# A change to a kernel

A Trainium2 kernel in Tile for eight cores. Each change is traced through the code before it is run; then its result is given, and at the end why.

## The inputs

From the reference program:

~~~python
D_MODEL = 1024
BATCH = 1
SEQ = 2048
DEPTH = 1
HEAD_DIM = 64
D_ATTN = D_MODEL // 2
D_RWKV = D_MODEL - D_ATTN
N_Q_HEADS = D_ATTN // HEAD_DIM
N_KV_HEADS = max(1, N_Q_HEADS // 4)
Q_PER_KV = N_Q_HEADS // N_KV_HEADS
D_KV = N_KV_HEADS * HEAD_DIM
WINDOW = 128
BLOCK = 128
N_BUCKETS = 32
MAX_DISTANCE = 128
N_RWKV_HEADS = D_RWKV // HEAD_DIM
LORA_DECAY = 64
LORA_ICLR = 64
LORA_GATE = 128
RWKV_COLS = 3 * D_RWKV + LORA_DECAY + LORA_ICLR + LORA_GATE
RWKV_SPLITS = (D_RWKV, 2 * D_RWKV, 3 * D_RWKV, 3 * D_RWKV + LORA_DECAY, 3 * D_RWKV + LORA_DECAY + LORA_ICLR)
D_IN = D_ATTN + 2 * D_KV + RWKV_COLS
D_FF = 4 * D_MODEL
CONV_WIDTH = 3
NORM_EPS = 1e-6
GN_EPS = 64e-5
NEG_INF = -1e30
kernel_name = "hymba_swa_sink_rwkv7_convffn_sandwich"
_drawn_inputs = setup_float32
def setup_float32(seed: int = 0) -> dict:
    key = jax.random.key(0)
    ks = jax.random.split(key, 24)
    L = DEPTH
    nrm = lambda k, shape, s: jax.random.normal(k, shape, jnp.float32) * s
    return {
        "x": jax.random.normal(ks[0], (BATCH, SEQ, D_MODEL), jnp.float32),
        "norm_mix_pre": 1.0 + nrm(ks[1], (L, D_MODEL), 0.02),
        "norm_mix_post": 1.0 + nrm(ks[2], (L, D_MODEL), 0.02),
        "norm_ffn_pre": 1.0 + nrm(ks[3], (L, D_MODEL), 0.02),
        "norm_ffn_post": 1.0 + nrm(ks[4], (L, D_MODEL), 0.02),
        "w_in": nrm(ks[5], (L, D_MODEL, D_IN), D_MODEL ** -0.5),
        "rel_bias": nrm(ks[6], (N_BUCKETS, N_Q_HEADS), 0.5),
        "sinks": nrm(ks[7], (L, N_Q_HEADS), 0.5),
        "rwkv_shift_mix": jax.random.uniform(ks[8], (L, RWKV_COLS), jnp.float32),
        "w0": jax.random.uniform(ks[9], (L, D_RWKV), jnp.float32, -5.0, 0.0),
        "w_decay_up": nrm(ks[10], (L, LORA_DECAY, D_RWKV), 0.5 * LORA_DECAY ** -0.5),
        "a0": nrm(ks[11], (L, D_RWKV), 0.1),
        "w_iclr_up": nrm(ks[12], (L, LORA_ICLR, D_RWKV), 0.5 * LORA_ICLR ** -0.5),
        "w_gate_up": nrm(ks[13], (L, LORA_GATE, D_RWKV), LORA_GATE ** -0.5),
        "k_k": 0.85 + nrm(ks[14], (L, D_RWKV), 0.05),
        "k_a": 1.0 + nrm(ks[15], (L, D_RWKV), 0.05),
        "r_k": nrm(ks[16], (L, N_RWKV_HEADS, HEAD_DIM), 0.1),
        "ln_x_g": 1.0 + nrm(ks[17], (L, D_RWKV), 0.02),
        "ln_x_b": nrm(ks[18], (L, D_RWKV), 0.02),
        "w_out": nrm(ks[19], (L, D_MODEL, D_MODEL), D_MODEL ** -0.5),
        "w_ffn_up": nrm(ks[20], (L, D_MODEL, 2 * D_FF), D_MODEL ** -0.5),
        "conv_w": nrm(ks[21], (L, CONV_WIDTH, 2 * D_FF), CONV_WIDTH ** -0.5),
        "conv_b": nrm(ks[22], (L, 2 * D_FF), 0.02),
        "w_ffn_down": nrm(ks[23], (L, D_FF, D_MODEL), D_FF ** -0.5),
    }
def setup_float32(seed=0):
    import zlib
    import numpy as np
    out = dict(_drawn_inputs(seed))
    spreads = {}
    factors = {'norm_mix_post': 3.38,
     'norm_ffn_pre': 3.603,
     'norm_ffn_post': 17.528,
     'sinks': 43.048,
     'ln_x_g': 3.685,
     'ln_x_b': 3.771,
     'conv_b': 3.479}
    for name, (base, spread) in spreads.items():
        noise = np.random.default_rng([zlib.crc32(name.encode()), seed]).standard_normal(out[name].shape)
        drawn = base * np.exp(spread * noise) if base else spread * noise
        out[name] = __import__('jax').numpy.asarray(drawn.astype(out[name].dtype))
    for name, factor in factors.items():
        out[name] = (out[name] * factor).astype(out[name].dtype)
    return out
def setup_inputs():
    return {k: jnp.asarray(v).astype(jnp.bfloat16) for k, v in setup_float32(0).items()}
~~~

## The kernel

This version passes the check below. Parts that the changes do not touch are left out, as marked.

~~~python
import numpy as np
import concourse.bass as bass
import concourse.tile as tile
from concourse import mybir
BF = mybir.dt.bfloat16
F32 = mybir.dt.float32
AF = mybir.ActivationFunctionType
ALU = mybir.AluOpType
AX = mybir.AxisListType
GROUP = [list(range(8))]
KAPPA = float(np.exp(-0.5))
NEG = -1e30
def input_shard_spec():
    return {}
def _constants():
    ident = np.eye(128, dtype=np.float32)
    bones = np.kron(np.eye(2), np.ones((64, 64))).astype(np.float32)
    center = ident - bones / 64.0
    i = np.arange(64)
    strict_u = np.tile((i[:, None] < i[None, :]).astype(np.float32), (2, 1))
    incl_u = np.tile((i[:, None] <= i[None, :]).astype(np.float32), (2, 1))
    strict_l = np.tile((i[:, None] > i[None, :]).astype(np.float32), (2, 1))
    eye2 = np.tile(np.eye(64, dtype=np.float32), (2, 1))
    return np.concatenate([ident, bones, bones / 64.0, center, strict_u, incl_u, -strict_l, eye2, -strict_u, -incl_u], axis=1)
# ... lines 25 to 38 left out
def kernel(tc, ins, outs):
# ... lines 40 to 50 left out
    scratch = nc.dram_tensor("bias_scratch", (128 * 3072 + 3072,), BF)
    pid = nc.partition_id()
    W = lambda n: ins[n][0]
    x_all = ins["x"][0]
    from contextlib import ExitStack
    with ExitStack() as top:
        P = top.enter_context
        per = P(tc.tile_pool(name="per", bufs=1))
        ring = P(tc.tile_pool(name="ring", bufs=2))
        psum = P(tc.tile_pool(name="psum", bufs=5, space=bass.MemoryType.PSUM))
        uid = [0]
        def T(pool, shape, dt, name):
            return pool.tile(shape, dt, name=name, tag=name)
# ... lines 64 to 66 left out
        def table(name):
            pl = nc.scalar.preload_act_table_set(name)
            for a in acts:
                tc.add_manual_dep(pl.ins, a.ins.name, order, reason="table set")
            acts.clear()
            loaded[0] = pl
        def act_fn(o_, i_, func, **kw):
            a = nc.scalar.activation(o_, i_, func, **kw)
            tc.add_manual_dep(a.ins, loaded[0].ins.name, order, reason="table set")
            acts.append(a)
        def PS(shape, dt=F32):
            uid[0] += 1
            return psum.tile(shape, dt, name="ps%d" % uid[0], tag="ps")
        def PA(shape, dt=F32):
            uid[0] += 1
            return psum.tile(shape, dt, name="pa%d" % uid[0], tag="pa", bufs=3)
# ... lines 83 to 88 left out
        ident = sl["ident"]
# ... lines 90 to 93 left out
        x2 = T(per, [128, 2, 1024], BF, "x2")
# ... lines 95 to 99 left out
        mx = mixctx.enter_context(tc.tile_pool(name="mx", bufs=1))
        mx2 = mixctx.enter_context(tc.tile_pool(name="mx2", bufs=2))
        s1ctx = ExitStack()
        s1 = s1ctx.enter_context(tc.tile_pool(name="s1", bufs=1))
        x_halo = s1.tile([128, 1024], BF, name="x_halo", tag="tC")
# ... lines 105 to 116 left out
        def load_row(eng, n):
            r0, k = rows[n]
            src = ins[n][0]
            if n == "r_k":
                src = src.rearrange("(a b) d -> a (b d)", b=2)
            else:
                src = src.rearrange("(n p) -> n p", p=128)
            eng.dma_start(prow[r0:r0 + k, :], src)
# ... lines 125 to 130 left out
        w_rv = ring.tile([128, 8, 512], BF, name="w_rv", tag="wu")
        w_att = T(mx, [128, 8, 768], BF, "w_att")
        w_in_src = W("w_in").rearrange("(k p) n -> p k n", p=128)
        def load_w(c0, c1):
            d0 = c0 if c0 < 1024 else c0 - 512
            nc.sync.dma_start(w_rw[:, :, d0:d0 + c1 - c0], w_in_src[:, :, 768 + c0:768 + c1])
# ... lines 137 to 175 left out
        def rsqrt_mean(pool, ss, scale, name, n=1):
            lg = pool.tile([128, n], F32, name=name + "l", tag="rsl", bufs=4)
            rs = pool.tile([128, n], F32, name=name + "r", tag="rsr", bufs=4)
            act_fn(lg[:], ss, AF.Ln, bias=epsn[:, 0:1], scale=scale)
            act_fn(rs[:], lg[:], AF.Exp, scale=-0.5)
            return rs
        MIX, W0, A0, KK, KA, RK, LG, LB, NM, NF = 0, 14, 18, 22, 26, 30, 34, 38, 42, 50
        hT = T(mx, [128, 8, 384], BF, "hT")
        def norm_t(src, dst, gain0, flag=None, after=None):
            junk = mx2.tile([128, 1024], BF, name="h", tag="h")
            ss = mx2.tile([128, 1], F32, name="ss", tag="ss")
            sq_ = nc.scalar.activation(junk[:], src, AF.Square, accum_out=ss[:])
            if after is not None:
                tc.add_manual_dep(sq_.ins, after.ins.name, order, reason="both row scales first")
            rs = rsqrt_mean(mx2, ss[:], 1.0 / 1024, "n")
            dg = mx2.tile([128, 128], BF, name="dg", tag="dg")
# ... lines 192 to 210 left out
        pp = PA([128, 64], BF)
        nc.tensor.transpose(pp[:, 0:58], prow[:], ident[0:58, 0:58])
        nc.vector.tensor_copy(par[:, 0:58], pp[:, 0:58])
        pcf = T(mx, [128, 2], F32, "pcf")
# ... lines 215 to 218 left out
        omm = T(mx, [128, 14], F32, "omm")
        nc.vector.tensor_scalar(omm[:], par[:, MIX:MIX + 14], -1.0, 1.0, ALU.mult, ALU.add)
        oka = T(s1, [128, 4], F32, "oka")
        nc.vector.tensor_scalar(oka[:], par[:, KA:KA + 4], -1.0, 1.0, ALU.mult, ALU.add)
        brk = T(mx, [128, 4, 128], BF, "brk")
        for p in range(4):
            nc.vector.tensor_scalar(brk[:, p], sl["bones"], par[:, RK + p:RK + p + 1], None, ALU.mult)
        table("sigmoid_and_others")
        def shift_mm(m):
            ps = (PA if 8 <= m < 11 else PS)([128, 257])
            w, c = (w_rv, m - 8) if 8 <= m < 12 else (w_rw, m if m < 8 else m - 4)
            for k in range(8):
                nc.tensor.matmul(ps[:], w[:, k, c * 128:(c + 1) * 128], hT[:, k, 127:384], start=(k == 0), stop=(k == 7))
            return ps
        def shift_scale(m, ps, eng=None):
            tmp = mx2.tile([128, 256], F32, name="shtmp", tag="shtmp")
            if eng is None:
                nc.scalar.activation(tmp[:], ps[:, 1:257], AF.Identity, scale=omm[:, m:m + 1])
            else:
                eng.tensor_scalar(tmp[:], ps[:, 1:257], omm[:, m:m + 1], None, ALU.mult)
            return tmp
        def shift_mix(m, ps, dst, eng=None, tmp=None):
            if tmp is None:
                tmp = shift_scale(m, ps, eng)
            nc.vector.scalar_tensor_tensor(dst, ps[:, 0:256], par[:, MIX + m:MIX + m + 1], tmp[:], ALU.mult, ALU.add)
        def shifted(m, dst):
            shift_mix(m, shift_mm(m), dst)
        def query_mm(j, ps=None, ks=range(8)):
            if ps is None:
                ps = PS([128, 256])
            for k in ks:
                nc.tensor.matmul(ps[:], w_att[:, k, j * 128:(j + 1) * 128], hT[:, k, 128:384], start=(k == 0), stop=(k == 7))
            return ps
        def query_out(j, ps):
            nc.scalar.activation(qz[0:64, j, 0, :], ps[0:64, :], AF.Identity, scale=0.125)
            nc.scalar.activation(qz[64:128, j, 1, :], ps[64:128, :], AF.Identity, scale=0.125)
        f2 = lambda t: t.rearrange("p a b -> p (a b)")
        v16 = lambda t: t[:].rearrange("p a (c b) -> p (a c) b", b=64)
        H = lambda hp: slice(hp * 64, hp * 64 + 64)
# ... lines 258 to 269 left out
        sqk = s1.tile([128, 4, 256], BF, name="sqk", tag="tB")
        rn = s1.tile([128, 4, 256], BF, name="rn", tag="tC")
        kp = T(s1, [128, 4, 256], BF, "kp")
        PP = T(s1, [128, 16, 65], BF, "PP")
        Pi = T(s1, [128, 16, 64], BF, "Pi")
        PT = T(mx, [128, 16], F32, "PT")
        nc.gpsimd.memset(PP[:, :, 0:1], 1.0)
        def keys(p):
            shifted(4 + p, kT[:, p])
            nc.vector.tensor_scalar(kkr[:, p], kT[:, p], par[:, KK + p:KK + p + 1], None, ALU.mult)
        def low_rank(p):
            ps = PS([128, 2, 256])
            nc.tensor.matmul(ps[:, 0], wdp[:, p * 128:(p + 1) * 128], L1[:], start=True, stop=True)
            nc.tensor.matmul(ps[:, 1], wap[:, p * 128:(p + 1) * 128], L1[:], start=True, stop=True)
            act_fn(thw[:, p], ps[:, 0], AF.Sigmoid, bias=par[:, W0 + p:W0 + p + 1])
            act_fn(tha[:, p], ps[:, 1], AF.Sigmoid, bias=par[:, A0 + p:A0 + p + 1])
        def decay(p):
            nc.vector.tensor_tensor_scan(cs[:, p * 256:(p + 1) * 256], f2(seg16[:])[:, 0:256], thw[:, p], 0.0, ALU.mult, ALU.add)
        def sq_keys(q):
            nc.vector.tensor_tensor(sqk[:, 2 * q:2 * q + 2], kkr[:, 2 * q:2 * q + 2], kkr[:, 2 * q:2 * q + 2], ALU.mult)
# ... lines 290 to 310 left out
        def key_norm(q):
            ps = PA([128, 512])
            nc.tensor.matmul(ps[:], sl["bones"], f2(sqk[:, 2 * q:2 * q + 2]), start=True, stop=True)
            lgt = T(s1, [128, 512], F32, "lgt%d" % q)
            nc.vector.tensor_scalar(lgt[:], ps[:], 1e-24, None, ALU.max)
            lgts.append(lgt)
        def key_rsqrt(q):
            act_fn(lgts[q][:], lgts[q][:], AF.Ln, scale=float(2.0 ** 20))
            act_fn(f2(rn[:, 2 * q:2 * q + 2]), lgts[q][:], AF.Exp, scale=-0.5, bias=epsn[:, 2:3])
        Bt = T(mx, [128, 16, 64], BF, "Bt")
        Kt = T(mx, [128, 16, 64], BF, "Kt")
        AR = T(mx, [128, 4, 2, 2, 128], BF, "AR")
# ... lines 323 to 342 left out
        nc.gpsimd.tensor_tensor(kp[:], tha[:], bc4(par[:, KA:KA + 4]), ALU.mult)
        nc.gpsimd.tensor_tensor(kp[:], kp[:], bc4(oka[:]), ALU.add)
        nc.gpsimd.tensor_tensor(kp[:], kp[:], kT[:], ALU.mult)
        nc.gpsimd.tensor_tensor(Kt[:], v16(kp), Pi[:], ALU.mult)
# ... lines 347 to 365 left out
        def bias_rows():
            ps = PA([8, 384])
            nc.tensor.matmul(ps[:], rb[:], oh[:], start=True, stop=True)
            nc.vector.tensor_tensor(brow[:], ps[:], ohn[:], ALU.add)
            nc.sync.dma_start(bass.AP(scratch, 0, [[384, 8], [3072, 128], [1, 384]]), brow[:].unsqueeze(1).broadcast_to([8, 128, 384]))
            nc.sync.dma_start(bias1[:], bass.AP(scratch, 127, [[3071, 128], [384, 8], [1, 256]]))
        def conv_params():
            cp_ = PA([128, 256], BF)
            for j in range(2):
                nc.tensor.transpose(cp_[:, j * 128:(j + 1) * 128], crow[:, j, :], ident)
            nc.vector.tensor_copy(cpar[:], cp_[:])
        XA = [T(mx, [128, 2, 4, 128], BF, "XA%d" % c) for c in range(2)]
# ... lines 378 to 384 left out
        def key_mm(g, ps, ks):
            for k in ks:
                nc.tensor.matmul(ps[:], wkd[:, k, g].rearrange("p a d -> p (a d)"), hT[:, k, :], start=(k == 0), stop=(k == 7))
        def key_out(g, ps):
            nc.scalar.copy(akT[:, g], ps[:])
        def value_proj(t):
            ps = PA([128, 128])
            for k in range(8):
                nc.tensor.matmul(ps[:], hT[:, k, t * 128:(t + 1) * 128], w_att[:, k, 640:768], start=(k == 0), stop=(k == 7))
            return lambda: nc.scalar.copy(avt[:, t].rearrange("p (g a d) -> p g a d", g=2, a=2), ps[:].rearrange("p (g d) -> p g d", g=2).unsqueeze(2).broadcast_to([128, 2, 2, 64]))
        soft, spsum, vtile = {}, {}, {}
        def score(b, j, pool):
            ps = pool([128, 2, 256])
            for g in range(2):
                nc.tensor.matmul(ps[:, g], qz[:, j, g, b * 128:(b + 1) * 128], akT[:, j // 2, b * 128:b * 128 + 256], start=True, stop=False)
                nc.tensor.matmul(ps[:, g], ident, bias1[:, j * 2 + g, :], start=False, stop=(b == 1))
                if b == 0:
                    nc.tensor.matmul(ps[:, g, 0:128], ident, pcn[:], start=False, stop=True)
            spsum[b, j] = ps
        def softmax(b, j):
            if j == 0:
                soft[b] = [T(s2, [128, 8, 256], BF, "Pm%d" % b)] + [T(s2, [128, 8], F32, "%s%d" % (n, b)) for n in ("mm", "nm", "sm", "sk")]
            Pm, mm, nm, sm, sk = soft[b]
            ps = spsum[b, j]
            h2_ = slice(j * 2, j * 2 + 2)
            nc.vector.tensor_reduce(mm[:, h2_], ps[:], AX.X, ALU.max)
            nc.vector.tensor_tensor(mm[:, h2_], mm[:, h2_], sinks[:, h2_], ALU.max)
            nc.vector.tensor_scalar(nm[:, h2_], mm[:, h2_], -1.0, None, ALU.mult)
            for g in range(2):
                i = j * 2 + g
                act_fn(Pm[:, i], ps[:, g], AF.Exp, bias=nm[:, i:i + 1], accum_out=sm[:, i:i + 1])
        def sinks_of(b):
            Pm, mm, nm, sm, sk = soft[b]
            nc.vector.tensor_tensor(sk[:], nm[:], sinks[:], ALU.add)
            act_fn(sk[:], sk[:], AF.Exp)
        def sums(b):
            Pm, mm, nm, sm, sk = soft[b]
            nc.vector.tensor_tensor(sm[:], sm[:], sk[:], ALU.add)
            nc.vector.reciprocal(sm[:], sm[:])
        def normalise(b):
            Pm, mm, nm, sm, sk = soft[b]
            nc.gpsimd.tensor_tensor(Pm[:, 5:8], Pm[:, 5:8], sm[:, 5:8].unsqueeze(2).broadcast_to([128, 3, 256]), ALU.mult)
            for i in range(5):
                nc.vector.tensor_scalar(Pm[:, i], Pm[:, i], sm[:, i:i + 1], None, ALU.mult)
        def turn(b, g):
            tp = PA([128, 2, 4, 128], BF)
            for kb in range(2):
                for j in range(4):
                    nc.tensor.transpose(tp[:, kb, j, :], soft[b][0][:, g * 4 + j, kb * 128:(kb + 1) * 128], ident)
            ptb = mx2.tile([128, 2, 512], BF, name="ptb", tag="ptb")
            (nc.vector.tensor_copy if g else nc.scalar.copy)(ptb[:], tp[:].rearrange("p a b c -> p a (b c)"))
            vtile[b, g] = ptb
        def values(b, g):
            ptb = vtile[b, g]
            ps = PA([128, 512])
            for kb in range(2):
                nc.tensor.matmul(ps[:], avt[:, b + kb, g * 128:(g + 1) * 128], ptb[:, kb], start=(kb == 0), stop=(kb == 1))
            for hp in range(2):
                (nc.vector.tensor_copy if g else nc.scalar.copy)(attnT[H(hp), 2 * g:2 * g + 2, b * 128:(b + 1) * 128], ps[H(hp), :].rearrange("p (j h q) -> p j h q", j=2, h=2)[:, :, hp])
        def warm(n):
            ps = PS([128, 512])
            for _ in range(n):
                nc.tensor.matmul(ps[:], ident, cst[:, 0:512], start=True, stop=True)
        def gate_rows():
            for q in range(2):
                ps = PA([128, 2, 256])
                for i in range(2):
                    p = q * 2 + i
                    nc.tensor.matmul(ps[:, i], wgp[:, p * 128:(p + 1) * 128], L2[:], start=True, stop=True)
                nc.scalar.copy(gate[:, q * 2:q * 2 + 2], ps[:])
            nc.gpsimd.tensor_tensor(vT[:], vT[:], gate[:], ALU.mult)
            nc.gpsimd.tensor_tensor(G1[:], gate[:], bc4(par[:, LG:LG + 4]), ALU.mult)
            nc.gpsimd.tensor_tensor(G2[:], gate[:], bc4(par[:, LB:LB + 4]), ALU.mult)
        def bonus(q):
            ps = PS([128, 512])
            for i in range(2):
                nc.tensor.matmul(ps[:, i * 256:(i + 1) * 256], brk[:, 2 * q + i], rk[:, 2 * q + i], start=True, stop=True)
            def out_part():
                bt = mx2.tile([128, 512], BF, name="bt", tag="ob")
                g2 = f2(G2[:, 2 * q:2 * q + 2])
                nc.vector.tensor_tensor(bt[:], ps[:], f2(vT[:, 2 * q:2 * q + 2]), ALU.mult)
                nc.vector.tensor_tensor(g2, g2, bt[:], ALU.add)
            return out_part
        def go(w, n=1):
            for _ in range(n):
                next(w, None)
        s1ctx.close()
        s2ctx = ExitStack()
        s2 = s2ctx.enter_context(tc.tile_pool(name="s2", bufs=1, reuse_waits="tile"))
        attnT = T(s2, [128, 4, 256], BF, "attnT")
        groups = [(cj, hp) for cj in range(2) for hp in range(2)]
        LQb, LQk, Ln_, WY = {}, {}, {}, {}
        nmask = sl["nmask"].unsqueeze(1).broadcast_to([128, 4, 128])
        mask2 = cst[:, 512:640].unsqueeze(1).broadcast_to([128, 4, 128])
        wo_a = T(s2, [128, 4, 1024], BF, "wo_a")
        wo_r = T(s2, [128, 4, 1024], BF, "wo_r")
        nc.sync.dma_start(wo_a[:], W("w_out")[0:512].rearrange("(j p) n -> p j n", p=128))
        nc.sync.dma_start(wo_r[:], W("w_out")[512:1024].rearrange("(j p) n -> p j n", p=128))
        e4 = sl["eye2"].unsqueeze(1).broadcast_to([128, 4, 64])
        cur = {}
        cs_ = lambda cp: slice(cp * 64, cp * 64 + 64)
        def chunk_systems(g):
            cj, hp = g
# ... lines 488 to 494 left out
            for p in range(4):
                for cp in range(2):
                    nc.tensor.matmul(bps[H(cp), p, :], Bt[H(hp), p * 4 + cj * 2 + cp, :], AR[H(hp), p, cj, :, cs_(cp)], start=True, stop=True)
            LQb[g] = T(s2, [128, 4, 128], BF, "LQb%d%d" % g)
            Ln_[g] = T(s2, [128, 4, 64], BF, "Ln%d%d" % g)
            nc.vector.tensor_tensor(Ln_[g][:], lps[:], sl["sl"].unsqueeze(1).broadcast_to([128, 4, 64]), ALU.mult)
            nc.vector.tensor_tensor(LQb[g][:], bps[:], nmask, ALU.mult)
        def key_systems(g):
            cj, hp = g
            kps = PS([128, 4, 128])
            for p in range(4):
                for cp in range(2):
                    nc.tensor.matmul(kps[H(cp), p, :], Kt[H(hp), p * 4 + cj * 2 + cp, :], AR[H(hp), p, cj, :, cs_(cp)], start=True, stop=True)
            LQk[g] = T(s2, [128, 4, 128], BF, "LQk%d%d" % g)
            nc.scalar.copy(LQk[g][:], kps[:])
            nc.gpsimd.tensor_tensor(LQk[g][:], LQk[g][:], mask2, ALU.mult)
        def inverse_start(g):
            pq = s2.tile([128, 2, 4, 64], BF, name="pq%d%d" % g, tag="pq%d%d" % g, bufs=2)
            nc.gpsimd.tensor_tensor(pq[:, 1], LQb[g][:, :, 0:64], e4, ALU.add)
            cur[g] = (Ln_[g], LQb[g][:, :, 0:64], None, pq)
        def square(g, it):
            pn, pt, both, nt = cur[g]
            pw = None
            if it < 5:
# ... lines 519 to 525 left out
                pw = s2.tile([128, 4, 64], BF, name="pw%d%d" % g, tag="pw%d%d" % g, bufs=2)
# ... lines 527 to 536 left out
            else:
                pq = s2.tile([128, 2, 4, 64], BF, name="pq%d%d" % g, tag="pq%d%d" % g, bufs=2)
            if it < 4:
                (nc.vector.tensor_copy if g[1] else nc.scalar.copy)(pq[:, 0], ps[:, :, 0])
            if it > 0:
                nc.vector.tensor_tensor(pq[:, 1], ps[:, :, 1], nt[:, 1], ALU.add)
            cur[g] = (pw, pq[:, 0], pq, pq)
        def token_major(src_of, dst, how):
            ps = PA([128, 4, 128], F32 if how == "center" else BF)
            for p in range(4):
                if how == "center":
                    nc.tensor.matmul(ps[:, p, :], src_of(p), sl["center"], start=True, stop=True)
                else:
                    nc.tensor.transpose(ps[:, p, :], src_of(p), ident)
            if how == "center":
                nc.scalar.copy(dst, ps[:])
            elif how == "negate":
                nc.vector.tensor_scalar(dst, ps[:], -1.0, None, ALU.mult)
            else:
                nc.vector.tensor_copy(dst, ps[:])
        ch = lambda t, cj: (lambda p: t[:, p * 4 + cj * 2:p * 4 + cj * 2 + 2, :].rearrange("q a b -> q (a b)"))
        def a_values(g):
            cj, hp = g
            ps = PS([128, 4, 64])
            for p in range(4):
                for cp in range(2):
                    s = H(cp)
                    nc.tensor.matmul(ps[s, p, :], LQk[g][s, p, 0:64], Vtk[s, cj, p, H(hp)], start=True, stop=True)
            nc.scalar.copy(XA[cj][:, hp, :, 64:128], ps[:])
        def weave_copies():
            for cj in range(2):
# ... lines 568 to 570 left out
                yield
                ps = PA([128, 4, 128], BF)
                for p in range(4):
                    nc.tensor.transpose(ps[:, p, :], AR[:, p, cj, 0], ident)
                nc.vector.tensor_copy(XA[cj][:, :, :, 0:64].rearrange("q h p k -> q p h k"), ps[:].rearrange("q p (h k) -> q p h k", h=2))
                yield
# ... lines 577 to 580 left out
        for i, g in enumerate(groups):
            chunk_systems(g)
            inverse_start(g)
            if i == 1:
                k0 = PS([128, 384])
                key_mm(0, k0, range(4))
            elif i == 2:
                key_mm(0, k0, range(4, 8))
                key_out(0, k0)
        for it in range(6):
# ... lines 591 to 598 left out
            if it == 0:
                q2 = PA([128, 256])
                query_mm(2, q2)
                for g in groups:
                    key_systems(g)
                q3 = PA([128, 256])
                query_mm(3, q3)
                bias_rows()
                query_out(2, q2)
                query_out(3, q3)
            elif it == 2:
                go(wcopy, 1)
            elif it == 4:
                value_proj(1)()
            elif it == 5:
                gate_rows()
                value_proj(2)()
        for g in groups:
            cj, hp = g
            ws = PS([128, 4, 128])
            for p in range(4):
                for cp in range(2):
                    s = H(cp)
                    nc.tensor.matmul(ws[s, p, :], cur[g][3][s, 1, p, :], XA[cj][s, hp, p, :], start=True, stop=True)
            WY[g] = T(s2, [128, 4, 128], BF, "WY%d%d" % g)
            if hp:
                nc.scalar.copy(WY[g][:], ws[:])
            else:
                nc.vector.tensor_copy(WY[g][:], ws[:])
        U, QT, EZs = {}, {}, {}
        Q2 = T(s2, [128, 4, 256], BF, "Q2")
        Oloc = T(s2, [128, 4, 256], F32, "Oloc")
        PTv = PT[:].rearrange("q (p c) -> q p c", p=4)
        ARc = lambda c: AR[:, :, c // 2, 1, (c % 2) * 64:(c % 2) * 64 + 64]
        scaled = lambda o_, i_, c, n: nc.vector.tensor_tensor(o_, i_, PTv[:, :, c:c + 1].broadcast_to([128, 4, n]), ALU.mult)
        def transition(c):
            cj, cp = c // 2, c % 2
            s = H(cp)
            ds = PS([128, 4, 128])
            for p in range(4):
                for hp in range(2):
                    g, h = (cj, hp), H(hp)
                    b_ = Btk[s, cj, p, h]
                    w_ = WY[g][s, p, 0:64]
                    nc.tensor.matmul(ds[h, p, 0:64], b_ if c == 0 else w_, w_ if c == 0 else b_, start=True, stop=False)
                    nc.tensor.matmul(ds[h, p, 0:64], sl["eye2"][s], sl["eye2"][s], start=False, stop=True)
                    nc.tensor.matmul(ds[h, p, 64:128], b_, WY[g][s, p, 64:128], start=True, stop=False)
                    nc.tensor.matmul(ds[h, p, 64:128], Ktk[s, cj, p, h], Vtk[s, cj, p, h], start=False, stop=True)
            if c == 0:
                EZs[1] = T(s2, [128, 4, 128], BF, "EZ1")
                scaled(EZs[1][:], ds[:], 0, 128)
            else:
                U[c] = T(s2, [128, 4, 128], BF, "U%d" % c)
                nc.scalar.copy(U[c][:], ds[:])
        def step(c):
            es = PS([128, 4, 128])
            for p in range(4):
                for hp in range(2):
                    h = H(hp)
                    nc.tensor.matmul(es[h, p, :], U[c][h, p, 0:64], EZs[c][h, p, :], start=True, stop=False)
                    nc.tensor.matmul(es[h, p, 64:128], ident[h, h], U[c][h, p, 64:128], start=False, stop=True)
            return es
        def unit_ops(c):
            cj, cp = c // 2, c % 2
            s = H(cp)
            qs, os_ = PS([128, 4, 64]), PS([128, 4, 64])
            for p in range(4):
                for hp in range(2):
                    g = (cj, hp)
                    h = H(hp)
                    Wm, Ym = WY[g][s, p, 0:64], WY[g][s, p, 64:128]
                    nc.tensor.matmul(qs[h, p, :], Wm, LQb[g][s, p, 64:128], start=True, stop=True)
                    nc.tensor.matmul(os_[h, p, :], Ym, LQb[g][s, p, 64:128], start=True, stop=False)
                    nc.tensor.matmul(os_[h, p, :], Vtk[s, cj, p, h], LQk[g][s, p, 64:128], start=False, stop=True)
            def out_part():
                if c == 0:
                    nc.vector.tensor_tensor(Q2[:, :, 0:64], qs[:], ARc(0), ALU.add)
                else:
                    QT[c] = T(s2, [128, 4, 64], BF, "QT%d" % c)
                    nc.vector.tensor_tensor(QT[c][:], qs[:], ARc(c), ALU.add)
                nc.scalar.copy(Oloc[:, :, c * 64:(c + 1) * 64], os_[:])
            return out_part
        def outputs(c):
            EZ = EZs[c]
            qs, os_ = PS([128, 4, 64]), PS([128, 4, 64])
            for p in range(4):
                for hp in range(2):
                    h = H(hp)
                    nc.tensor.matmul(qs[h, p, 0:64], EZ[h, p, 0:64], QT[c][h, p, :], start=True, stop=True)
                    nc.tensor.matmul(os_[h, p, :], EZ[h, p, 64:128], QT[c][h, p, :], start=True, stop=True)
            def out_part():
                nc.scalar.copy(Q2[:, :, c * 64:(c + 1) * 64], qs[:])
                ol = Oloc[:, :, c * 64:(c + 1) * 64]
                nc.vector.tensor_tensor(ol, os_[:], ol, ALU.add)
            return out_part
        send = T(s2, [128, 4, 128], BF, "send")
        transition(0)
        transition(1)
        transition(2)
        for c in range(1, 4):
            es = step(c)
            if c < 3:
                EZs[c + 1] = T(s2, [128, 4, 128], BF, "EZ%d" % (c + 1))
                scaled(EZs[c + 1][:], es[:], c, 128)
                if c == 1:
                    transition(3)
                    k1 = PA([128, 384])
                else:
                    key_mm(1, k1, range(2))
            else:
                ee = T(s2, [128, 4, 64], BF, "EE")
                scaled(ee[:], es[:, :, 0:64], c, 64)
                scaled(send[:, :, 64:128], es[:, :, 64:128], c, 64)
                key_mm(1, k1, range(2, 4))
                et = PS([128, 4, 64])
                for p in range(4):
                    for hp in range(2):
                        h = H(hp)
                        nc.tensor.matmul(et[h, p, :], ee[h, p, :], ident[h, h], start=True, stop=True)
                nc.vector.tensor_copy(send[:, :, 0:64], et[:])
        every = T(s2, [128, 8, 512], BF, "every")
        Zall = T(s2, [128, 8, 256], BF, "Zall")
        zv = Zall[:].rearrange("q r (p b) -> q r p b", p=4)
        nc.gpsimd.memset(Zall[:, 0], 0.0)
        with tc.collective(replica_groups=GROUP, shared_outs=[every[:]], sems=1) as cc:
            (recv,) = cc.sems
            inc = cc.remote_dma_broadcast_einops(every[:], send[:].rearrange("p a b -> p (a b)"), remote_sem=recv, repeat="R p f -> S p R f")
            score(1, 0, PA)
            key_mm(1, k1, range(4, 8))
            key_out(1, k1)
            score(1, 1, PA)
            unit_ops(1)()
            softmax(1, 0)
            unit_ops(2)()
            softmax(1, 1)
            later = unit_ops(3)
            cc.wait_inc(recv, inc, acquire=[every[:]])
        ev = every[:].rearrange("q r (p b) -> q r p b", p=4)
        nc.vector.tensor_copy(zv[:, 1], ev[:, 0, :, 64:128])
        for j in range(1, 7):
            zs = PS([128, 4, 64])
            for p in range(4):
                for hp in range(2):
                    h = H(hp)
                    nc.tensor.matmul(zs[h, p, :], ev[h, j, p, 0:64], zv[h, j, p, :], start=True, stop=True)
            nc.vector.tensor_tensor(zv[:, j + 1], zs[:], ev[:, j, :, 64:128], ALU.add)
            later()
            if j < 4:
                later = outputs(j)
            elif j < 6:
                later = bonus(j - 4)
            else:
                score(1, 2, PA)
        Z0 = T(s2, [128, 4, 64], BF, "Z0")
        nc.vector.tensor_copy(Z0[:].rearrange("p a b -> p (a b)"), Zall[:, bass.ds(pid, 1), :].rearrange("p a b -> p (a b)"))
        unit0 = unit_ops(0)
        softmax(1, 2)
        unit0()
        rwT = T(s2, [128, 4, 256], BF, "rwT")
        gn = []
        for q in range(2):
            ps = PS([128, 2, 256])
            for i in range(2):
                p = q * 2 + i
                for hp in range(2):
                    h = H(hp)
                    nc.tensor.matmul(ps[h, i, :], Z0[h, p, :], Q2[h, p, :], start=True, stop=True)
            ob = mx2.tile([128, 512], BF, name="ob", tag="ob")
            nc.vector.tensor_tensor(ob[:], ps[:].rearrange("p a b -> p (a b)"), f2(Oloc[:, 2 * q:2 * q + 2]), ALU.add)
            gn.append(ob)
        score(1, 3, PA)
        vss = []
        for q in range(2):
            sqo = mx2.tile([128, 512], BF, name="sqo", tag="sqo")
            nc.scalar.activation(sqo[:], gn[q][:], AF.Square)
            vs = PS([128, 512])
            nc.tensor.matmul(vs[:], sl["bmean"], sqo[:], start=True, stop=True)
            vss.append(vs)
        score(0, 0, PS)
        score(0, 1, PS)
        mos = {t: [None, None] for t in range(2)}
        def half_out(t, lhs, w, first):
            for hf in range(2):
                if first:
                    mos[t][hf] = PS([128, 512])
                for j in range(4):
                    nc.tensor.matmul(mos[t][hf][:], lhs[:, j, t * 128:(t + 1) * 128], w[:, j, hf * 512:(hf + 1) * 512], start=(first and j == 0), stop=(not first and j == 3))
        rgs = []
        for q in range(2):
            lg = mx2.tile([128, 512], F32, name="lgg", tag="lgg")
            act_fn(lg[:], vss[q][:], AF.Ln, bias=epsn[:, 1:2])
            rg = mx2.tile([128, 512], BF, name="rg", tag="rg")
            act_fn(rg[:], lg[:], AF.Exp, scale=-0.5)
            nc.vector.tensor_tensor(gn[q][:], gn[q][:], f2(G1[:, 2 * q:2 * q + 2]), ALU.mult)
            rgs.append(rg)
        softmax(1, 3)
        for q in range(2):
            nc.vector.tensor_tensor(rgs[q][:], rgs[q][:], gn[q][:], ALU.mult)
            nc.vector.tensor_tensor(f2(rwT[:, 2 * q:2 * q + 2]), rgs[q][:], f2(G2[:, 2 * q:2 * q + 2]), ALU.add)
        sinks_of(1)
        score(0, 2, PS)
        sums(1)
        normalise(1)
        softmax(0, 0)
        half_out(1, rwT, wo_r, True)
        score(0, 3, PA)
        softmax(0, 1)
        turn(1, 0)
        turn(1, 1)
        softmax(0, 2)
        half_out(0, rwT, wo_r, True)
        softmax(0, 3)
        sinks_of(0)
        values(1, 0)
        values(1, 1)
        sums(0)
        normalise(0)
        value_proj(0)()
        conv_params()
        def split_squares(parts, out_name, then=None):
            ssp = mx2.tile([128, 2], F32, name="ssp", tag="ssp", bufs=4)
            b0 = mx2.tile([128, 1], F32, name="b0", tag="sst", bufs=4)
            for hf, src in enumerate(parts):
                sqm = mx2.tile([128, 512], BF, name="sqm", tag="sqo")
                nc.scalar.activation(sqm[:], src, AF.Square, accum_out=ssp[:, hf:hf + 1])
                if hf == 0:
                    nc.vector.tensor_scalar(b0[:], ssp[:, 0:1], 1.0 / 1024, 1e-6, ALU.mult, ALU.add)
                if then is not None:
                    then(hf)
            return ssp, b0, out_name
        def row_scale(parts):
            ssp, b0, out_name = parts
            lg = mx2.tile([128, 1], F32, name=out_name + "l", tag="rsl", bufs=4)
            rs = mx2.tile([128, 1], F32, name=out_name + "r", tag="rsr", bufs=4)
            act_fn(lg[:], ssp[:, 1:2], AF.Ln, bias=b0[:], scale=1.0 / 1024)
            act_fn(rs[:], lg[:], AF.Exp, scale=-0.5)
            return rs
        halves = (slice(0, 512), slice(512, 1024))
        mgs = {}
        def gained(t):
            def f(hf):
                mgs[t, hf] = mx2.tile([128, 512], BF, name="xt", tag=("rg" if hf else "ob"))
                nc.vector.tensor_tensor(mgs[t, hf][:], mos[t][hf][:], gpost[:, halves[hf]], ALU.mult)
            return f
        def residual(t, rs, hf):
            f = halves[hf]
            nc.vector.scalar_tensor_tensor(x2[:, t, f], mgs[t, hf][:], rs[:], x_own[:, t, f], ALU.mult, ALU.add)
        half_out(1, attnT, wo_a, False)
        turn(0, 0)
        turn(0, 1)
        p1 = split_squares([m[:] for m in mos[1]], "m1", gained(1))
        m1 = row_scale(p1)
        values(0, 0)
        values(0, 1)
# ... lines 853 to 855 left out
        wus = W("w_ffn_up").rearrange("(k p) n -> p k n", p=128)
        wu = []
        def up_chunk(i, pool, n):
            w = pool.tile([128, 8, 2, 256], BF, name="wu%d" % i, tag="wu", bufs=n)
            for gv in range(2):
                nc.sync.dma_start(w[:, :, gv, :], wus[:, :, gv * 4096 + i * 256:gv * 4096 + (i + 1) * 256])
            wu.append(w)
        for i in range(2):
            up_chunk(i, ring, 2)
        def up_mm(ps, f, gv, c0, c1):
            for k in range(8):
                nc.tensor.matmul(ps[:, c0:c1], wu[f // 2][:, k, gv, (f % 2) * 128:(f % 2) * 128 + 128], hT2[:, k, c0:c1], start=(k == 0), stop=(k == 7))
        ups = {}
        def spread(t, dg):
            for q in range(2):
                tp = PA([128, 4, 128])
                for k in range(4):
                    nc.tensor.matmul(tp[:, k, :], x2[:, t, (q * 4 + k) * 128:(q * 4 + k + 1) * 128], dg[:], start=True, stop=True)
                g = par[:, NF + q * 4:NF + q * 4 + 4].unsqueeze(2)
                nc.vector.tensor_tensor(hT2[:, q * 4:q * 4 + 4, 2 + t * 128:130 + t * 128], tp[:], g.broadcast_to([128, 4, 128]), ALU.mult)
        def first_half(i):
            ups[i] = (PA if i == 5 else PS)([128, 258])
            up_mm(ups[i], i // 2, i % 2, 130, 258)
        dgs = {t: mx2.tile([128, 128], BF, name="dg", tag="dg") for t in (1, 0)}
        n1 = row_scale(split_squares([x2[:, 1, f] for f in halves], "n1"))
        nc.vector.tensor_scalar(dgs[1][:], ident, n1[:], None, ALU.mult)
        p0 = split_squares([m[:] for m in mos[0]], "m0", gained(0))
        m0 = row_scale(p0)
        warm(5)
        residual(0, m0, 0)
        residual(0, m0, 1)
        p0 = split_squares([x2[:, 0, f] for f in halves], "n0")
        spread(1, dgs[1])
        n0 = row_scale(p0)
        halo = T(s2, [128, 8, 2], BF, "halo")
        nc.vector.tensor_copy(halo[:], hT2[:, :, 256:258])
        hall = T(s2, [128, 8, 16], BF, "hall")
        ccx = ExitStack()
        cc = ccx.enter_context(tc.collective(replica_groups=GROUP, shared_outs=[hall[:]], sems=1))
        (recv,) = cc.sems
        inc = cc.remote_dma_broadcast_einops(hall[:], f2(halo[:]), remote_sem=recv, repeat="R p f -> S p R f")
        nc.vector.tensor_scalar(dgs[0][:], ident, n0[:], None, ALU.mult)
        warm(4)
        for i in range(2):
            first_half(i)
        spread(0, dgs[0])
        for i in range(2, 6):
            first_half(i)
        table("gelu_apprx_tanh_and_others")
        cc.wait_inc(recv, inc, acquire=[hall[:]])
        ccx.close()
        nc.vector.tensor_scalar(hT2[:, :, 0:2], hall[:, bass.ds((pid + 7) % 8, 1), :].rearrange("p a (k c) -> p (a k) c", c=2), pcf[:, 0:1], None, ALU.mult)
        byhand.close()
        s2ctx.close()
        mixctx.close()
        ff = P(tc.tile_pool(name="ff", bufs=1))
        ff2 = P(tc.tile_pool(name="ff2", bufs=2))
        for i in range(2, 16):
            up_chunk(i, ff, 3)
        wds = W("w_ffn_down").rearrange("(c f p) n -> c p f n", p=128, f=4)
        wd = []
        for i in range(8):
            w = T(ff, [128, 4, 1024], BF, "wd%d" % i)
            nc.sync.dma_start(w[:], wds[i])
            wd.append(w)
        act = T(ff, [128, 32, 256], BF, "act")
        for f in range(32):
            ys = []
            for gv in range(2):
                m = gv * 32 + f
                if 2 * f + gv in ups:
# ... lines 927 to 931 left out
                y = ff2.tile([128, 256], F32, name="y%d" % gv, tag="y%d" % gv, bufs=3)
                nc.scalar.activation(y[:], ps[:, 2:258], AF.Identity, scale=cpar[:, 128 + m:129 + m], bias=cpar[:, 192 + m:193 + m])
                nc.vector.scalar_tensor_tensor(y[:], ps[:, 1:257], cpar[:, 64 + m:65 + m], y[:], ALU.mult, ALU.add)
                yb = ff2.tile([128, 256], F32 if gv == 0 else BF, name="yb%d" % gv, tag="yb%d" % gv, bufs=3)
                nc.vector.scalar_tensor_tensor(yb[:], ps[:, 0:256], cpar[:, m:m + 1], y[:], ALU.mult, ALU.add)
                ys.append(yb)
            ga = ff2.tile([128, 256], BF, name="ga", tag="ga", bufs=3)
# ... lines 939 to 941 left out
        for t in range(2):
            fo = [PS([128, 512]) for _ in range(2)]
            ssp = ff2.tile([128, 2], F32, name="fssp", tag="fssp")
            mg = T(ff, [128, 1024], BF, "mg%d" % t)
            for hf in range(2):
                fs = slice(hf * 512, (hf + 1) * 512)
                for f in range(32):
                    nc.tensor.matmul(fo[hf][:], act[:, f, t * 128:(t + 1) * 128], wd[f // 4][:, f % 4, fs], start=(f == 0), stop=(f == 31))
                sqm = ff2.tile([128, 512], BF, name="fsq", tag="fsq")
                nc.scalar.activation(sqm[:], fo[hf][:], AF.Square, accum_out=ssp[:, hf:hf + 1])
                if hf == 0:
                    b0 = ff2.tile([128, 1], F32, name="fb0", tag="fb0")
                    nc.vector.tensor_scalar(b0[:], ssp[:, 0:1], 1.0 / 1024, 1e-6, ALU.mult, ALU.add)
                nc.vector.tensor_tensor(mg[:, fs], fo[hf][:], gpost2[:, fs], ALU.mult)
            lg = ff2.tile([128, 1], F32, name="flg", tag="flg")
            rs = ff2.tile([128, 1], F32, name="frs", tag="frs")
            act_fn(lg[:], ssp[:, 1:2], AF.Ln, bias=b0[:], scale=1.0 / 1024)
            act_fn(rs[:], lg[:], AF.Exp, scale=-0.5)
            ob = [T(ff, [128, 256], BF, "outb%d%d" % (t, i)) for i in range(4)]
            rv = [T(ff, [128, 8, 256], BF, "rv%d%d" % (t, i)) for i in range(4)]
            ov = out[0].rearrange("(r t p) f -> t p r f", t=2, p=128)[t]
            for i in range(4):
                fs = slice(i * 256, (i + 1) * 256)
                nc.vector.scalar_tensor_tensor(ob[i][:], mg[:, fs], rs[:], x2[:, t, fs], ALU.mult, ALU.add)
            with tc.collective(replica_groups=GROUP, shared_outs=[r[:] for r in rv], sems=4) as cc:
                incs = [cc.remote_dma_broadcast_einops(rv[i][:], ob[i][:], remote_sem=cc.sems[i], repeat="R p f -> S p R f") for i in range(4)]
                for i in range(4):
                    cc.wait_inc(cc.sems[i], incs[i], acquire=[rv[i][:]])
                    nc.sync.dma_start(ov[:, :, i * 256:(i + 1) * 256], rv[i][:])
~~~

## The check

Each version is built for the chip and then run in the instruction-level simulator with its race detector on. The run must end, and the outputs must be finite and agree with the reference within bounds. A version can fail by a data race, a semaphore race, a deadlock, NaN or inf, wrong values, a read of memory that it has not written, or a refusal by the build. The simulator fills memory that was never written with NaN and refuses most reads of bytes that still belong to an earlier tile. Tile gives a tile its slot at its first write; tiles of one tag take their slots in the order in which the code first writes them, while other ready work may be reordered; a deadlock over slots is found when the kernel is built. The race detector takes semaphore waits and drains, with what follows from them, as order. Queue order serves between TensorE's matmuls and transposes, except in the row-tile case below; on another engine it does not order a compute instruction's write after an earlier compute instruction's read, whatever the distance. It also counts as data races, when nothing orders them, two engines on one PSUM bank and 32-partition quadrant, reads included; two matmuls from different row tiles of one tiling mode into one bank and quadrant; and two Pool instructions in which different Q7 cores both read or both write the same 16 partitions, the cores being counted from each operand's start partition. A wait on an engine's compute instruction covers its earlier compute instructions. Most reads of SBUF or PSUM bytes last written under another tensor's name are refused, padding included.

## Change 1, to the kernel above

~~~diff
--- before.py
+++ after.py
@@ -726,11 +726,12 @@
             score(1, 0, PA)
             key_mm(1, k1, range(4, 8))
             key_out(1, k1)
+            softmax(1, 0)
             score(1, 1, PA)
-            unit_ops(1)()
-            softmax(1, 0)
+            u1 = unit_ops(1)
+            softmax(1, 1)
+            u1()
             unit_ops(2)()
-            softmax(1, 1)
             later = unit_ops(3)
             cc.wait_inc(recv, inc, acquire=[every[:]])
         ev = every[:].rearrange("q r (p b) -> q r p b", p=4)
@@ -742,18 +743,18 @@
                     h = H(hp)
                     nc.tensor.matmul(zs[h, p, :], ev[h, j, p, 0:64], zv[h, j, p, :], start=True, stop=True)
             nc.vector.tensor_tensor(zv[:, j + 1], zs[:], ev[:, j, :, 64:128], ALU.add)
+            if j == 6:
+                Z0 = T(s2, [128, 4, 64], BF, "Z0")
+                nc.vector.tensor_copy(Z0[:].rearrange("p a b -> p (a b)"), Zall[:, bass.ds(pid, 1), :].rearrange("p a b -> p (a b)"))
             later()
             if j < 4:
                 later = outputs(j)
+            elif j < 5:
+                later = unit_ops(0)
             elif j < 6:
-                later = bonus(j - 4)
+                later = bonus(0)
             else:
-                score(1, 2, PA)
-        Z0 = T(s2, [128, 4, 64], BF, "Z0")
-        nc.vector.tensor_copy(Z0[:].rearrange("p a b -> p (a b)"), Zall[:, bass.ds(pid, 1), :].rearrange("p a b -> p (a b)"))
-        unit0 = unit_ops(0)
-        softmax(1, 2)
-        unit0()
+                later = bonus(1)
         rwT = T(s2, [128, 4, 256], BF, "rwT")
         gn = []
         for q in range(2):
@@ -766,7 +767,8 @@
             ob = mx2.tile([128, 512], BF, name="ob", tag="ob")
             nc.vector.tensor_tensor(ob[:], ps[:].rearrange("p a b -> p (a b)"), f2(Oloc[:, 2 * q:2 * q + 2]), ALU.add)
             gn.append(ob)
-        score(1, 3, PA)
+        score(1, 2, PA)
+        later()
         vss = []
         for q in range(2):
             sqo = mx2.tile([128, 512], BF, name="sqo", tag="sqo")
@@ -774,6 +776,7 @@
             vs = PS([128, 512])
             nc.tensor.matmul(vs[:], sl["bmean"], sqo[:], start=True, stop=True)
             vss.append(vs)
+        score(1, 3, PA)
         score(0, 0, PS)
         score(0, 1, PS)
         mos = {t: [None, None] for t in range(2)}
@@ -791,11 +794,12 @@
             act_fn(rg[:], lg[:], AF.Exp, scale=-0.5)
             nc.vector.tensor_tensor(gn[q][:], gn[q][:], f2(G1[:, 2 * q:2 * q + 2]), ALU.mult)
             rgs.append(rg)
+        softmax(1, 2)
         softmax(1, 3)
+        sinks_of(1)
         for q in range(2):
             nc.vector.tensor_tensor(rgs[q][:], rgs[q][:], gn[q][:], ALU.mult)
             nc.vector.tensor_tensor(f2(rwT[:, 2 * q:2 * q + 2]), rgs[q][:], f2(G2[:, 2 * q:2 * q + 2]), ALU.add)
-        sinks_of(1)
         score(0, 2, PS)
         sums(1)
         normalise(1)
@@ -815,17 +819,21 @@
         normalise(0)
         value_proj(0)()
         conv_params()
-        def split_squares(parts, out_name, then=None):
-            ssp = mx2.tile([128, 2], F32, name="ssp", tag="ssp", bufs=4)
-            b0 = mx2.tile([128, 1], F32, name="b0", tag="sst", bufs=4)
+        def sq_half(name, st, hf, src, then=None):
+            if st is None:
+                st = (mx2.tile([128, 2], F32, name="ssp", tag="ssp", bufs=4), mx2.tile([128, 1], F32, name="b0", tag="sst", bufs=4), name)
+            sqm = mx2.tile([128, 512], BF, name="sqm", tag="sqo")
+            nc.scalar.activation(sqm[:], src, AF.Square, accum_out=st[0][:, hf:hf + 1])
+            if hf == 0:
+                nc.vector.tensor_scalar(st[1][:], st[0][:, 0:1], 1.0 / 1024, 1e-6, ALU.mult, ALU.add)
+            if then is not None:
+                then(hf)
+            return st
+        def split_squares(parts, name, then=None):
+            st = None
             for hf, src in enumerate(parts):
-                sqm = mx2.tile([128, 512], BF, name="sqm", tag="sqo")
-                nc.scalar.activation(sqm[:], src, AF.Square, accum_out=ssp[:, hf:hf + 1])
-                if hf == 0:
-                    nc.vector.tensor_scalar(b0[:], ssp[:, 0:1], 1.0 / 1024, 1e-6, ALU.mult, ALU.add)
-                if then is not None:
-                    then(hf)
-            return ssp, b0, out_name
+                st = sq_half(name, st, hf, src, then)
+            return st
         def row_scale(parts):
             ssp, b0, out_name = parts
             lg = mx2.tile([128, 1], F32, name=out_name + "l", tag="rsl", bufs=4)
@@ -877,16 +885,21 @@
             ups[i] = (PA if i == 5 else PS)([128, 258])
             up_mm(ups[i], i // 2, i % 2, 130, 258)
         dgs = {t: mx2.tile([128, 128], BF, name="dg", tag="dg") for t in (1, 0)}
-        n1 = row_scale(split_squares([x2[:, 1, f] for f in halves], "n1"))
+        g0 = gained(0)
+        s1_ = sq_half("n1", None, 0, x2[:, 1, halves[0]])
+        s0_ = sq_half("m0", None, 0, mos[0][0][:], g0)
+        sq_half("n1", s1_, 1, x2[:, 1, halves[1]])
+        n1 = row_scale(s1_)
         nc.vector.tensor_scalar(dgs[1][:], ident, n1[:], None, ALU.mult)
-        p0 = split_squares([m[:] for m in mos[0]], "m0", gained(0))
-        m0 = row_scale(p0)
+        sq_half("m0", s0_, 1, mos[0][1][:], g0)
+        m0 = row_scale(s0_)
         warm(5)
         residual(0, m0, 0)
         residual(0, m0, 1)
         p0 = split_squares([x2[:, 0, f] for f in halves], "n0")
         spread(1, dgs[1])
         n0 = row_scale(p0)
+        nc.vector.tensor_scalar(dgs[0][:], ident, n0[:], None, ALU.mult)
         halo = T(s2, [128, 8, 2], BF, "halo")
         nc.vector.tensor_copy(halo[:], hT2[:, :, 256:258])
         hall = T(s2, [128, 8, 16], BF, "hall")
@@ -894,12 +907,9 @@
         cc = ccx.enter_context(tc.collective(replica_groups=GROUP, shared_outs=[hall[:]], sems=1))
         (recv,) = cc.sems
         inc = cc.remote_dma_broadcast_einops(hall[:], f2(halo[:]), remote_sem=recv, repeat="R p f -> S p R f")
-        nc.vector.tensor_scalar(dgs[0][:], ident, n0[:], None, ALU.mult)
         warm(4)
-        for i in range(2):
-            first_half(i)
         spread(0, dgs[0])
-        for i in range(2, 6):
+        for i in range(5):
             first_half(i)
         table("gelu_apprx_tanh_and_others")
         cc.wait_inc(recv, inc, acquire=[hall[:]])
~~~

### Trace

1. The hunks, in order.
 - Collective block: `softmax(1, 0)` moves above `score(1, 1, PA)`, and `softmax(1, 1)` moves between `unit_ops(1)` and its out part `u1()`. Touches tags ps, pa, Pm1, QT1 and QT2.
 - Prefix loop: `Z0` is built at j == 6 before `later()`. `unit_ops(0)` is issued at j = 4, `bonus(0)` at j = 5, `bonus(1)` at j = 6.
 - After the `gn` loop: `score(1, 2, PA)`, then `later()`, which is the out part of `bonus(1)`. Touches tag ob.
 - `score(1, 3, PA)` moves behind the `vss` loop.
 - `softmax(1, 2)` moves to just before `softmax(1, 3)`, and `sinks_of(1)` moves ahead of the rwT loop.
 - `split_squares` is split through `sq_half`; tags ssp, sst, sqo.
 - n1 and m0 squares are interleaved with `g0 = gained(0)`.
 - `dgs[0]` moves ahead of the halo collective; `spread(0)` comes before the first halves, of which only five remain.

2. Collective block. `softmax(1, 0)` allocates `soft[1]` under `j == 0`, and `softmax(1, 1)` still follows it. The pa tiles are k1, score(1,0) and score(1,1): three tiles for `bufs=3`, with k1 read by `key_out(1, k1)`. `score(1, 1)` uses `akT[:, 0]`, since `j // 2` is 0, already written by `key_out(0, k0)`. For ps, unit_ops(1) takes two and unit_ops(2) two more; `u1()` is written before the latter and needs only its own banks and ARc(1). No reader there waits on a later tile. The block closes.

3. Prefix loop by hand.
 - j = 1: zs takes one ps slot beside unit 3's two; `later()` writes QT[3] and Oloc chunk 3; `outputs(1)` takes two.
 - j = 4: zs, then the out part of `outputs(3)`, then unit_ops(0) takes two.
 - j = 5: zs, then unit 0's out part writes `Q2[:, :, 0:64]` and `Oloc[:, :, 0:64]`; `bonus(0)` takes one.
 - j = 6: zs, `zv[:, 7]`, Z0, the out part of `bonus(0)`, then `bonus(1)` takes one.

 At most three ps tiles are needed together. Is any Q2 chunk unwritten at the gn matmuls? Chunks 1, 2 and 3 are written at j = 2, 3 and 4, chunk 0 at j = 5. All four exist first. QT[3] is written at j = 1, and `outputs(3)` reads it after its issue at j = 3.

4. Z0 reads `Zall[:, bass.ds(pid, 1), :]`. Row 0 is the memset, row 1 the copy, and rows 2 to 7 come from j = 1 to 6. The copy is written after the j = 6 add, so every value of pid finds its row written. All these writers precede it in the code, so Tile's dependency covers them; same tensor name.

5. Tag ob, mx2 with `bufs=2`. Former first writes: bt0, bt1, ob0, ob1. Now: bt0, ob0, ob1, bt1. Both ob tiles live until `rgs[q][:], rgs[q][:], gn[q][:]`, which stands later in the code than bt1's first write. Question: does this lock the build?
 - bt0 is in slot A and is released after its G2 add. ob0 takes B and ob1 takes A (or the reverse). bt1 must wait for the release of ob0 or ob1.
 - ob0's last accessor needs rg[0], from lgg, from vs0, from sqo0, from ob0; plus `gn[0] * G1`. None reads G2, bt1 or bonus(1)'s bank.
 - Does bonus(1)'s held ps tile starve that chain? The ps order is bonus(1), gn ps0, gn ps1, vs0, vs1: exactly five for `bufs=5`. score(0,0) and score(0,1) then take the banks of ps0 and ps1, freed by the adds that make ob0 and ob1. score(0,2) takes vs0's after its Ln.
 - The rg and lgg tags hold two tiles each, so `rg[0]` and `rg[1]` need no third slot.

 So `rgs[0] * gn[0]` becomes ready without bt1, ob0 is released, bt1 follows, G2[:, 2:4] is added, and rwT's second half reads it. Work that is ready may be reordered past the blocked bt1, so there is no cycle. The ff weights have the same form visibly: fourteen `up_chunk(i, ff, 3)` writes precede every one of their readers. Only the vector order of a few operations shifts; the suspicion ends in delay, not deadlock.

6. Reuse of ob0's bytes by bt1: earlier accessors are the Square on ScalarE and two VectorE instructions. VectorE queue order alone would not order the overwrite against a read, but a release depends on all accessors, and the new tile waits on it. bt1 reads only its own bytes. No unordered access.

7. G2: the add of `bonus(1)` is now after the gn loop but before `f2(G2[:, 2 * q:2 * q + 2])` in the rwT loop, so the read still gets the sum. Even if the dependency were held per tile, only the rwT add would wait, not `rgs[0] * gn[0]`. Closed.

8. softmax(1,2) and (1,3): pa holds score(1,2) and score(1,3); the next pa tile, `score(0, 3, PA)`, has the third slot. `sinks_of(1)` reads all of nm, whose columns 0 to 7 are written by j = 0..3, all above it. `sums(1)` still follows. Closed.

9. PSUM partition rules. unit_ops(0) uses row half s = 0–63 and writes both column halves h; gn uses row half h into column half h, so different row tiles land in different quadrants. In `os_` each start/stop pair finishes before the next start. As the Trainium skill says of has_written, a start clears bits over the bank and written quadrants, not data; finished sums survive.

10. `sq_half`: for hf == 0 it creates ssp and b0 and writes column 0; hf == 1 writes column 1, and `row_scale` reads `ssp[:, 1:2]` and b0 after both. n1 and m0 interleave with two ssp and two sst tiles out of four. sqm uses sqo, two slots, each dead after its Square. `s1_` is not the pool `s1`. g0 writes mgs[0,0] (tag ob) and mgs[0,1] (tag rg), while mgs[1,*] hold one slot each. mos[0] and x2[:, 1] need their last writes before this; lines 853 to 855 are left out, and the old code read the same tiles from this same region, with m0's first half merely moved up behind one n1 square.

11. ScalarE and VectorE both read mos[0][hf], a bank conflict if simultaneous. The pair existed in `split_squares`, and Tile serialises two engines on one bank. Closed by that tracker.

12. `dgs[0]` is written after n0 and before `spread(0, dgs[0])`; dg has two slots, dgs[1] written first. `spread(0)` writes hT2 columns 2..129, while the first halves read 130..257 from `spread(1)`. Disjoint.

13. Only ups[0..4] remain, five ps tiles for five slots, after warm(4)'s tile is finished. For f = 2, gv = 1 the test `2 * f + gv in ups` is false, so m = 34 takes the other branch. Its lines are left out; every f from 3 up must use it, and it needs wu[1], loaded in ring, with all hT2 columns written by then. ups[0] and ups[1] are read at f = 0, freeing ps slots whichever tag that branch uses. The final read of ups[4] is at f = 2, gv = 0.

14. Weighing: the riskiest new access is bt1 against the two live ob tiles. It closes because `rgs[q][:], rgs[q][:], gn[q][:]` depends on nothing behind bt1, and five ps slots suffice meanwhile. The remaining doubt is the unseen branch for the sixth up tile. The forecast is a pass.

Verdict before the run: it passes the check (chance of passing: 85 in 100).

### Result

The version deadlocked.

~~~text
concourse.bass_interp.DeadlockException: Deadlock detected!
Tile bt_1938 (needed by I-1939, InstTensorTensor from kernel.py::465) is waiting for a slot of tag 'ob' of pool 'mx2' (bufs=2); all of that tag's slots are held by ob_1924, ob_1931.
If the tiles on a line above must be live at the same time, raise bufs= for their tag or give some of them another tag.
Core 0, ins I-1940, InstTensorTensor from kernel.py::466 deadlocked waiting for instruction I-1939, InstTensorTensor from kernel.py::465 to complete in instruction I-1940
Core 0, ins I-1972, InstTensorTensor from kernel.py::795 deadlocked waiting for instruction I-1940, InstTensorTensor from kernel.py::466 to start in instruction I-1972
Core 0, ins I-1977, InstTensorTensor from kernel.py::795 deadlocked waiting for instruction I-1972, InstTensorTensor from kernel.py::795 to start in instruction I-1977
Core 0, ins I-1978, InstTensorReduce from kernel.py::410 deadlocked waiting for instruction I-1977, InstTensorTensor from kernel.py::795 to start in instruction I-1978
Core 0, ins I-1979, InstTensorTensor from kernel.py::411 deadlocked waiting for instruction I-1978, InstTensorReduce from kernel.py::410 to complete in instruction I-1979
Core 0, ins I-1980, InstTensorScalarPtr from kernel.py::412 deadlocked waiting for instruction I-1979, InstTensorTensor from kernel.py::411 to complete in instruction I-1980
Core 0, ins I-1981, InstActivation from kernel.py::74 deadlocked waiting for instruction I-1980, InstTensorScalarPtr from kernel.py::412 to complete in instruction I-1981
Core 0, ins I-1981, InstActivation from kernel.py::74 deadlocked waiting for instruction I-1978, InstTensorReduce from kernel.py::410 to complete in instruction I-1981
Core 0, ins I-1982, InstActivation from kernel.py::74 deadlocked waiting for instruction I-1978, InstTensorReduce from kernel.py::410 to complete in instruction I-1982
Core 0, ins I-1982, InstActivation from concourse/kernel
~~~

## Trying a fix

The message says that `bt_1938`, written at line 465, waits for a slot of `ob`, which has two, both held by `ob_1924` and `ob_1931`. These are the two tiles of `gn`; their last reads are `rgs[q][:], rgs[q][:], gn[q][:]`, written later. The waits to start put VectorE instructions in code order: the G1 product I-1972 (line 795) behind I-1940 (the G2 add, line 466), then I-1977 and the softmax. So the releases stand behind bt1's write, and step 5's reordering is unavailable. Moving `later()` for `bonus(1)` below the `gn` loop set this off. The message is cut in a ScalarE line. A repair can give bt1 a slot free at that place. Tag `ptb` has two slots of 2048 bytes, and its printed tiles come only later, in `turn`; restoring the old place would undo the change.

~~~diff
--- before.py
+++ after.py
@@ -461,5 +461,5 @@
                 nc.tensor.matmul(ps[:, i * 256:(i + 1) * 256], brk[:, 2 * q + i], rk[:, 2 * q + i], start=True, stop=True)
             def out_part():
-                bt = mx2.tile([128, 512], BF, name="bt", tag="ob")
+                bt = mx2.tile([128, 512], BF, name="bt", tag="ptb")
                 g2 = f2(G2[:, 2 * q:2 * q + 2])
                 nc.vector.tensor_tensor(bt[:], ps[:], f2(vT[:, 2 * q:2 * q + 2]), ALU.mult)
~~~

Tag ob then holds only the two gn tiles, and bt0 and bt1 find the two ptb slots empty. Both are dead at their G2 adds, before turn(1, 0) writes ptb, so every wait points backwards in code order. The pool does not grow, since bt needs 1024 of 2048 bytes. Counted in code order, in the parts that change 1 touches ps needs at most five tiles and pa at most three. The left-out branch for the sixth up tile and lines 853 to 855 remain the doubt. Chance of passing: 87 in 100.

The patched version passed the check.

The run confirms that moving `bt` to tag `ptb` removes the deadlock and that no further fault shows in the simulator; the patched version was not run on a chip. The patch cures the fault for the check. It keeps the whole change, and gives up only that the tiles of `turn` share two slots with `bt`. A tag of its own for `bt` would remove the same wait, at up to 2 KiB more per partition. Two sentences before the run say too much. Tag `ob` also carries the `hf == 0` tiles of `gained`, which are written after the last reads of the `gn` tiles. And restoring the old place of this `later()` would take back one move, not the whole change.

## Why change 1 failed

The rule that decides the case: a tile whose tag is full waits for a release, and where the engine is held in code order, that release must not depend on work written behind the waiting write on the same engine.

In the kernel before the change, the out part of `bonus(1)` ran before the `gn` loop. The code wrote both `bt` tiles, with the adds that release them, before either `ob` tile, so every wait for a slot pointed backwards in the code.

On a chip. The build stops while the instructions are being ordered, so no program exists and nothing reaches a chip.

The trace in hindsight. Step 5 found the exact spot: four first writes on two slots, with both ob tiles live at bt1. It then closed it with "Work that is ready may be reordered past the blocked bt1, so there is no cycle". That turned a permission into a guarantee. The chain it cleared ("None reads G2, bt1 or bonus(1)'s bank") covers data only and leaves out the engine. In the printed code bt1's write, the G2 add, `gn * G1` and the releasing multiply are all `nc.vector` calls in that order, so without a reorder the cycle is complete.

Its comparison with `up_chunk(i, ff, 3)` does not fit. Those blocked writes are `nc.sync` DMAs and their readers are TensorE matmuls, so a blocked write does not stand in front of its own releasers on one engine.

Step 7 ("only the rwT add would wait") and step 14's forecast repeat the error. Step 6 also miscounts: ob0 has three VectorE accessors, the add that writes it, the G1 product and the `rgs` product, and the last two are written after bt1.

To carry over. When a change moves a tile's first write behind tiles of the same tag that fill its slots, check which engine runs the readers that free them. If the engine is held in code order and those readers, or work that they depend on, are written later on the engine of the blocked write, expect a deadlock and do not rely on the scheduler moving them forward.
